# A change to a kernel

A Trainium2 kernel in raw Bass. Each change is traced through the code before it is run; then its result is given, and at the end why.

## The inputs

From the reference program:

~~~python
D_MODEL = 1024
BATCH = 1
SEQ = 256
DEPTH = 2
DEC_BATCH = 8
DEC_SEQ = 8
PAST_LEN = 2048
PAGE_SIZE = 128
GM_WIDTH = 1024
GM_GROUPS = 4
GM_GROUP_DIM = GM_WIDTH // GM_GROUPS
GM_CHUNK = 128
HG_HEADS = 8
HG_DK = 128
HG_DV = 128
HG_WIDTH = HG_HEADS * HG_DK
HG_CHUNK = 64
D_FF = 2816
N_EXPERTS = 8
TOP_K = 2
D_FF_EXPERT = 2816
N_DENSE = (DEPTH + 1) // 2
N_MOE = DEPTH // 2
IN_COLS = 2 * GM_WIDTH + 4 * HG_WIDTH + 2 * D_MODEL
EPS = 1e-6
kernel_name = "hybrid_gmlp_hgrn2_decoder_step"
_drawn_inputs = setup_inputs
def setup_inputs(seed: int = 0) -> dict:
    key = jax.random.key(seed)
    ks = jax.random.split(key, 40)
    nrm = lambda k, shape, s: jax.random.normal(k, shape, jnp.float32) * s
    d = D_MODEL
    return {
        "x_prompt": nrm(ks[0], (BATCH, SEQ, d), 1.0),
        "x_sample": nrm(ks[1], (DEC_BATCH, DEC_SEQ, d), 1.0),
        "c_prompt": nrm(ks[2], (BATCH, d), 1.0),
        "c_sample": nrm(ks[3], (DEC_BATCH, d), 1.0),
        "state_hgrn": nrm(ks[4], (DEPTH, DEC_BATCH, HG_HEADS, HG_DK, HG_DV), 0.5),
        "w_in": nrm(ks[5], (DEPTH, d, IN_COLS), d ** -0.5),
        "gm_ln_w": 1.0 + nrm(ks[6], (DEPTH, GM_WIDTH), 0.02),
        "gm_ln_b": nrm(ks[7], (DEPTH, GM_WIDTH), 0.02),
        "gm_ws": nrm(ks[8], (DEPTH, GM_GROUPS, GM_CHUNK, GM_CHUNK), GM_CHUNK ** -0.5),
        "gm_bs": 1.0 + nrm(ks[9], (DEPTH, GM_GROUPS, GM_CHUNK), 0.02),
        "hg_lb_raw": nrm(ks[10], (DEPTH, HG_WIDTH), 0.5),
        "hg_norm_w": 1.0 + nrm(ks[11], (DEPTH, HG_DV), 0.02),
        "w_branch_a": nrm(ks[12], (DEPTH, GM_WIDTH, d), GM_WIDTH ** -0.5),
        "w_branch_b": nrm(ks[13], (DEPTH, HG_WIDTH, d), HG_WIDTH ** -0.5),
        "w_out": nrm(ks[14], (DEPTH, d, d), d ** -0.5),
        "w_ada": nrm(ks[15], (DEPTH, d, 6 * d), 0.5 * d ** -0.5),
        "b_ada": nrm(ks[16], (DEPTH, 6 * d), 0.02),
        "norm_pre_mix": 1.0 + nrm(ks[17], (DEPTH, d), 0.02),
        "norm_post_mix": 1.0 + nrm(ks[18], (DEPTH, d), 0.02),
        "norm_pre_ffn": 1.0 + nrm(ks[19], (DEPTH, d), 0.02),
        "norm_post_ffn": 1.0 + nrm(ks[20], (DEPTH, d), 0.02),
        "w_ffn_gate": nrm(ks[21], (N_DENSE, d, D_FF), d ** -0.5),
        "w_ffn_up": nrm(ks[22], (N_DENSE, d, D_FF), d ** -0.5),
        "w_ffn_down": nrm(ks[23], (N_DENSE, D_FF, d), D_FF ** -0.5),
        "w_router": nrm(ks[24], (N_MOE, d, N_EXPERTS), d ** -0.5),
        "b_router": nrm(ks[25], (N_MOE, N_EXPERTS), 0.01),
        "w_exp_gate": nrm(ks[26], (N_MOE, N_EXPERTS, d, D_FF_EXPERT), d ** -0.5),
        "w_exp_up": nrm(ks[27], (N_MOE, N_EXPERTS, d, D_FF_EXPERT), d ** -0.5),
        "w_exp_down": nrm(ks[28], (N_MOE, N_EXPERTS, D_FF_EXPERT, d), D_FF_EXPERT ** -0.5),
    }
def setup_inputs(seed=0):
    import zlib
    import numpy as np
    out = dict(_drawn_inputs(seed))
    spreads = {}
    factors = {'gm_ln_w': 7.736,
     'gm_ln_b': 8.885,
     'gm_bs': 10.394,
     'hg_norm_w': 3.793,
     'norm_post_mix': 2.731,
     'norm_post_ffn': 3.095,
     'b_router': 2.852}
    for name, (base, spread) in spreads.items():
        noise = np.random.default_rng([zlib.crc32(name.encode()), seed]).standard_normal(out[name].shape)
        drawn = base * np.exp(spread * noise) if base else spread * noise
        out[name] = __import__('jax').numpy.asarray(drawn.astype(out[name].dtype))
    for name, factor in factors.items():
        out[name] = (out[name] * factor).astype(out[name].dtype)
    return out
~~~

## The kernel

This version passes the check below. Parts that the changes do not touch are left out, as marked.

~~~python
from contextlib import ExitStack
import numpy as np
import concourse.bass as bass
from concourse import mybir
F32 = mybir.dt.float32
F32R = mybir.dt.float32r
I32 = mybir.dt.int32
U8 = mybir.dt.uint8
U32 = mybir.dt.uint32
ALU = mybir.AluOpType
ACT = mybir.ActivationFunctionType
AX = mybir.AxisListType
P = 128
D = 1024
KD = D // P
TP = 256
NS, LS = 8, 8
TS = NS * LS
T = TP + TS
SEQS = 1 + NS
TT = 3
# ... lines 22 to 24 left out
KF = FF // P
NE = 8
# ... lines 27 to 31 left out
EXTRA = 4
JOBS = NE + EXTRA
GROUPS = [(0, 512), (1024, 512), (2048, 384)]
GPAIRS = KD * len(GROUPS)
PAIRS = GPAIRS + KF // 2
HI_RING, RAW_RING = 5, 7
TQ = T // 4
AHEAD = 2
def side_units():
# ... lines 41 to 48 left out
    for p in range(PAIRS):
        plan[p] = [(number + i, what, k) for i, (what, k) in enumerate(units[p])]
        number += len(units[p])
    return plan, number
SIDE, JAUX = side_units()
assert JAUX % 2 == 0
FILLS = {28: 0, 30: 1}
HM_TILES = (2, 0, 1)
HM_BANKS = ((4, 5, 6), (2, 1, 4))
TABLE_PAIRS = {17: 0, 20: 1, 22: 2, 25: 3, 28: 4}
# ... lines 59 to 64 stand in the diff
TURNED = {tile_at(k)[0]: s for units in SIDE.values() for s, what, k in units if what == "turn"}
PARTS = ["f", "q", "v", "i", "u", "g", "A", "ga", "gb", "B", "O"]
COL = {"u": 0, "v": 1024, "q": 2048, "f": 3072, "i": 4096, "g": 5120, "ga": 6144, "gb": 7168}
RIDES = {("ga", 0): [(0, "o", 0), (9, "norm", 0)],
         ("ga", 1): [(0, "o", 1), (4, "within", 0), (9, "norm", 1)],
         ("ga", 2): [(0, "o", 2), (4, "read", 0), (9, "norm", 2), (10, "step", 0), (12, "step", 1)],
         ("ga", 3): [(0, "o", 3), (4, "read", 1), (9, "norm", 3), (10, "step", 2), (12, "step", 3)],
         ("gb", 0): [(0, "read", 2), (4, "step", 4), (6, "step", 5), (8, "read", 3), (12, "step", 6), (14, "step", 7)],
         ("gb", 1): [(0, "read", 4), (4, "step", 8), (6, "step", 9), (8, "read", 5), (12, "step", 10), (14, "step", 11)],
         ("gb", 2): [(0, "read", 6), (4, "read", 7), (8, "spread", 0), (9, "spread", 1), (10, "step", 12), (12, "step", 13),
                     (14, "spread", 2), (15, "spread", 3)],
         ("gb", 3): [(1, "norm", 4), (6, "step", 14), (10, "step", 15)]}
# ... lines 77 to 86 left out
SH1, SC1, G1, SH2, SC2, G2 = range(6)
# ... lines 88 to 147 left out
class Seen:
    def __init__(self, eng):
        self.eng, self.n = eng, {}
    def next(self, sem):
        self.n[id(sem)] = self.n.get(id(sem), 0) + 1
        self.eng.wait_ge(sem, self.n[id(sem)])
# ... lines 154 to 157 left out
    def step(self, ins, sem):
        ins.then_inc(sem, 1)
        self.next(sem)
def build(nc, a, out):
    ctx = ExitStack()
    with ctx:
        sems = {}
        def sem(name):
            if name not in sems:
                sems[name] = ctx.enter_context(nc.semaphore(name))
            return sems[name]
        low = (nc.sbuf_base + 31) // 32 * 32
        def at(name, shape, dt, offset):
            return nc.alloc_sbuf_tensor_at(name, shape, dt, offset=low + offset, align_bytes=16)
        RING = 0
        O_X = 73728
        O_H1 = O_X + 10240
# ... lines 175 to 179 left out
        O_I = O_K + 10240
        O_V = O_I + 12288
        O_A = O_V + 12288
# ... lines 183 to 194 left out
        X = at("x", [P, KD, T], F32, O_X)
# ... lines 196 to 223 left out
        SA = at("sa", [P, KD, T], F32, O_A)
# ... lines 225 to 229 left out
        XTM = at("xtm", [P, TT, D], F32, O_I)
# ... lines 231 to 240 left out
        O_R = RING + 8 * D * RAW_RING
# ... lines 242 to 247 left out
        SG = at("sg", [P, 2, 512], F32, O_R + 2560)
        YEL = at("yel", [P, D], F32R, O_R + 6656)
        YEH = at("yeh", [P, D], F32R, O_R + 10752)
        PTS = at("pts", [P, T], F32R, O_R + 14848)
# ... lines 252 to 257 stand in the diff
        S1 = at("s1", [P, TT, NE], F32, R0 + 320)
        S2 = at("s2", [P, TT, NE], F32, R0 + 416)
        SEL = at("sel", [P, TT, NE], F32, R0 + 512)
        WT = at("wt", [P, TT, NE], F32, R0 + 608)
        PR = at("pr", [P, TT, 4], F32, R0 + 704)
        POS = at("pos", [P, TT, NE], F32, R0 + 768)
        CNT = at("cnt", [P, 8, NE], F32, R0 + 864)
        POSJ = at("posj", [P, TT, JOBS + 1], F32, R0 + 1184)
        WJ = at("wj", [P, TT, JOBS + 1], F32, R0 + 1376)
        OH = at("oh", [P, 3, EXTRA, NE], F32, O_H1 + 16384)
        JT = at("jt", [P, EXTRA, TT, NE], F32, O_H1 + 16768)
        PRE = at("pre", [P, 3, 16], F32, O_H1 + 17152)
        JR = at("jr", [P, EXTRA, TT], F32, O_H1 + 17344)
        XI = at("xi", [1, 8], I32, R0 + 1824)
        XF = at("xf", [P, 8], F32, R0 + 1856)
        o = O_M
        CF = at("cf", [P, C_N], F32, o)
        CSF = at("csf", [P, KD, SEQS], F32, o + 7952)
        ROOT1 = at("root1", [P, 1], F32, o + 8288)
        EPST = at("epst", [P, 1], F32, o + 8304)
        MARK = at("mark", [P, 7], F32, o + 8320)
        CM = at("cm", [P, 8, P], U8, o + 2112)
        ONESR = at("ones", [P, P], F32R, o + 3136)
        ONES = ONESR[:, :].bitcast(F32)
        MOD = at("mod", [P, ADA_SLOTS * KD, SEQS], F32, o + 3648)
# ... lines 283 to 288 left out
        AM = at("am", [P, KD, SEQS], F32, o + 12512)
# ... lines 290 to 302 left out
        PS = ctx.enter_context(nc.psum_tensor("ps", [P, 8, 512], F32))
        ident = CF[:, C_ID:C_ID + P]
# ... lines 305 to 319 left out
        sq_made, sq_used, ms_made, std_made = sem("sq_made"), sem("sq_used"), sem("ms_made"), sem("std_made")
        dve_step = sem("dve_step")
        x_ready = sem("x_ready")
# ... lines 323 to 326 left out
        m_aux_in, m_aux_out, p_made, gt_hi = sem("m_aux_in"), sem("m_aux_out"), sem("p_made"), sem("gt_hi")
        m_tile, xe_in, xe_out, y_hi = sem("m_tile"), sem("xe_in"), sem("xe_out"), sem("y_hi")
        xe_hi, idx_made, xg_in, hd_stored = sem("xe_hi"), sem("idx_made"), sem("xg_in"), sem("hd_stored")
# ... lines 330 to 347 left out
        def _(sp):
# ... lines 349 to 352 left out
            def load_unit(n):
# ... lines 354 to 371 left out
                if n >= RAW_UNITS:
                    sp.wait_ge(unit_used, n - RAW_UNITS + 1)
# ... lines 374 to 376 left out
            for n in range(len(UNITS)):
                load_unit(n)
                for s in range(3):
                    first = last[s] + RAW_UNITS - 1
                    if n == first and s != 1:
                        sp.wait_ge(sem("on_made"), s // 2 + 1)
# ... lines 383 to 385 left out
            def load_job(job, e, first=False):
# ... lines 387 to 389 left out
                for n in range(PAIRS):
                    if not (first and n < RAW_RING):
                        sp.wait_ge(m_used, job * PAIRS + (n - RAW_RING + 1))
# ... lines 393 to 401 left out
                    if first and n == RAW_RING - 1:
                        for i, t in enumerate(HM_TILES):
                            rows = P if t < 2 else TS
                            sp.wait_ge(sem("hm0_out"), i + 1)
                            sp.wait_ge(sem("hm1_out"), i + 1)
                            sp.dma_start(HD[1 + P * t:1 + P * t + rows, :], HMF[0:rows, t, :]).then_inc(hd_stored, 16)
            sp.wait_ge(unit_used, len(UNITS))
            sp.wait_ge(psum_out, CHUNKS)
            load_job(0, 0, first=True)
            with sp.Fori(1, NE) as job:
                load_job(job, job)
            sp.wait_ge(sem("routed"), 1)
            extra = sp.value_load(XI[0:1, 4:5], min_val=0, max_val=EXTRA)
            with sp.Fori(0, EXTRA) as k:
# ... lines 416 to 429 stand in the diff
            V = nc.vector
            made_lo = [0]
            def lo_until(n):
# ... lines 433 to 439 left out
            def modulation(g, bank=7):
                see.next(turned)
# ... lines 442 to 453 left out
            def pause_turned(s):
                modulation(PAUSE_GROUPS[s])
# ... lines 456 to 463 left out
            def st(ins):
                see.step(ins, dve_step)
            def v3(t):
                return t[:, 0:KD * T].rearrange("p (k t) -> p k t", k=KD)
            nsq = [0]
            def stats_dve(n, size, tiles, rows=P):
                nsq[0] += tiles
                dve.wait_ge(sq_used, nsq[0])
# ... lines 472 to 474 left out
                see.step(V.reciprocal(RSTD[0:rows, 0:n], RST[0:rows, 0:n]), dve_step if rows == P else sem("heads_rstd"))
            def rstd_dve(bank, lows=None):
                nsq[0] += KD
                see.next(std_made)
                V.reciprocal(RSTD[:, 0:TQ], RST[:, 0:TQ]).then_inc(sem("recip_made"), 1)
                if lows is not None:
                    lo_until(lows)
                see.next(sem("rstd_spread"))
                return PS[:, bank, 0:T]
            def seq(m):
                return m[:, :, 1:SEQS].unsqueeze(3).broadcast_to([P, m.shape[1], NS, LS])
            def samples(t):
                return t[:, :, TP:T].rearrange("p k (s t) -> p k s t", s=NS)
# ... lines 488 to 533 left out
            def gate_dve(l, w, kind):
                g = mod_tile(l, kind)
                dve.wait_ge(ada_made, made_group(l, kind))
                see.step(V.tensor_tensor(AM[:, :, :], MOD[:, g:g + KD, :],
                                         VEC[:, 1, w + 8 * l:w + 8 * l + 8].unsqueeze(2).broadcast_to([P, KD, SEQS]),
                                         ALU.mult), sem("gate_made"))
            def gated(d):
                return see.note(V.tensor_scalar(SA[:, d, 0:TP], SA[:, d, 0:TP], AM[:, d, 0:1], None, ALU.mult), dve_step)
# ... lines 542 to 549 left out
            def post_norm_dve(c=None):
                rb = rstd_dve(4)
                made = []
                for q in range(5):
                    s, p = slice(2 * q, 2 * q + 2), slice(2 * q - 2, 2 * q)
                    if q == 3 and c is not None:
                        dve.wait_ge(psum_out, c + 1)
                        dve.wait_ge(dve_step, gated_samples(3))
                    if q < 4:
                        made.append(see.note(V.tensor_tensor(SA[:, s, :], SA[:, s, :], over_k(rb, 2),
                                                             ALU.mult), dve_step))
                    if q:
                        dve.wait_ge(dve_step, made[q - 1])
                        V.tensor_tensor(X[:, p, :], X[:, p, :], SA[:, p, :], ALU.add).then_inc(x_ready, 2)
                        see.n[id(x_ready)] = see.n.get(id(x_ready), 0) + 2
# ... lines 565 to 936 left out
            def m_lo_part(job, n):
                w = 4 * GROUPS[n % PAIRS // KD][1] if n % PAIRS < GPAIRS else 2 * D
                dve.wait_ge(m_hi, job * PAIRS + (n + 1))
                V.tensor_tensor(MLO[:, n % RAW_RING, 0:w], MRAW[:, n % RAW_RING, 0:w],
                                MHI[:, n % HI_RING, 0:w].bitcast(F32), ALU.subtract).then_inc(m_lo, 1)
# ... lines 942 to 946 left out
            def picked(src):
                see.step(V.tensor_copy(IW[:, :], src), sem("iw_made"))
# ... lines 949 to 953 left out
            for i in range(TT):
                dve.wait_ge(sem("hm_in"), i + 1)
                V.tensor_copy(*hm_unit(i, 0)).then_inc(sem("hm0_out"), 1)
            st(V.memset(LG[:, :, :], 0.0))
            dve.wait_ge(sem("wr_in"), 32)
            see.next(sem("lg_in"))
# ... lines 960 to 974 left out
            see.step(V.memset(SEL[TS:P, 2, :], 0.0), sem("sel_made"))
# ... lines 976 to 980 left out
            see.next(sem("top_exp"))
# ... lines 982 to 987 left out
            see.next(sem("pos_in"))
# ... lines 989 to 994 left out
            V.tensor_copy(WJ[:, :, 0:NE], WT[:, :, :])
            V.memset(POSJ[:, :, JOBS:], -1.0)
            st(V.memset(WJ[:, :, JOBS:], 0.0))
# ... lines 998 to 1012 stand in the diff
                else:
                    st(V.tensor_copy(XF[:, 4:5], CNT[:, 5, NE - 1:NE]))
                    V.tensor_copy(XI[0:1, 0:5], XF[0:1, 0:5]).then_inc(sem("routed"), 1)
                    see.next(sem("routed"))
# ... lines 1017 to 1035 left out
            def extra_slots():
# ... lines 1037 to 1040 left out
                st(V.tensor_reduce(JR[:, :, :], JT[:, :, :, :], AX.X, ALU.add))
                st(V.tensor_scalar(POSJ[:, :, NE:NE + EXTRA].rearrange("p t k -> p k t"), JR[:, :, :], -1.0, None, ALU.add))
            def extra_weights():
                n = [P, EXTRA, TT, NE]
                st(V.tensor_tensor(JT[:, :, :, :], WT[:, :, :].unsqueeze(1).broadcast_to(n),
                                   OH[:, 0].unsqueeze(2).broadcast_to(n), ALU.mult))
                st(V.tensor_reduce(JR[:, :, :], JT[:, :, :, :], AX.X, ALU.add))
                V.tensor_copy(WJ[:, :, NE:NE + EXTRA].rearrange("p t k -> p k t"), JR[:, :, :])
                st(V.tensor_tensor(OH[:, 2], OH[:, 0], CF[:, C_IOTA8:C_IOTA8 + 8].unsqueeze(1).broadcast_to([P, EXTRA, NE]),
# ... lines 1050 to 1055 stand in the diff
                        for i in range(2):
                            dve.wait_ge(gate_out, job * 6 + (2 * (p // KD) + i + 1))
                            if i == 0:
                                dve.wait_ge(m_tile, job * 9 + (3 * (p // KD) + 2))
                            else:
                                dve.wait_ge(m_used, job * PAIRS + (p + 1))
                            V.tensor_tensor(SG[:, i, 0:w], SG[:, i, 0:w],
                                            PS[:, GROUP_BANKS[p // KD][2 * i + 1], 0:w], ALU.mult)\
                                .then_inc(prod_made, 1)
                    if p == PAIRS - 1:
                        for h in range(2):
                            dve.wait_ge(y_hi, job * 2 + (h + 1))
                            ins = V.scalar_tensor_tensor(YEL[:, 512 * h:512 * h + 512], PS[:, DOWN_BANKS[h], :], SW[:, 0:1],
# ... lines 1069 to 1076 stand in the diff
                        dve.wait_ge(y_made, job + 1)
                        V.tensor_copy(SW[:, :], IW[:, 0:1])
                    if p - 1 in FILLS:
                        low_fill(FILLS[p - 1], job * 2 + (2 + FILLS[p - 1]))
                    for s, what, k in SIDE[p]:
                        bank = 4 + s % 2
                        if what == "combine":
                            dve.wait_ge(m_aux_in, job * JAUX + (s + 1))
                            V.tensor_tensor(SA[:, k, :], SA[:, k, :], PS[:, bank, 0:T], ALU.add)\
                                .then_inc(m_aux_out, 1)
                        elif what == "turn":
                            f0, nf = tile_at(k)
                            dve.wait_ge(gt_hi, job * 6 + (k + 1))
                            V.tensor_tensor(GTL[:, f0:f0 + nf, :],
                                            PS[:, bank, 0:nf * P].rearrange("p (k n) -> p k n", k=nf),
                                            GTH[:, f0:f0 + nf, :].bitcast(F32), ALU.subtract)\
                                .then_inc(m_aux_out, 1)
                        elif what == "place":
                            dve.wait_ge(m_aux_in, job * JAUX + (s + 1))
                            V.tensor_copy(PTS[:, :], PS[:, bank, 0:T]).then_inc(m_aux_out, 1)
                        else:
                            dve.wait_ge(m_aux_in, job * JAUX + (s + 1))
                            V.tensor_copy(IW[:, :], PS[:, bank, 0:2]).then_inc(m_aux_out, 1)
                            dve.wait_ge(m_aux_out, job * JAUX + (AHEAD + s + 1))
# ... lines 1101 to 1109 left out
            extra = dve.value_load(XI[0:1, 4:5], min_val=0, max_val=EXTRA)
            with dve.Fori(0, EXTRA) as k:
                with dve.If(k < extra):
                    job_dve(k + NE)
# ... lines 1114 to 1136 stand in the diff
            A = nc.scalar
            made_hi = [0]
            def hi_until(n):
                while made_hi[0] < min(n, len(SPLIT)):
# ... lines 1141 to 1145 left out
                    A.activation(WHI[:, h % HI_UNITS, 0:w], RAW[:, u % RAW_UNITS, 0:w], ACT.Copy).then_inc(hi_made, 1)
                    made_hi[0] += 1
            def rows_done(at_):
                if at_ in ROWS_AT and ROWS_AT[at_][1] == KD - 2:
                    act.wait_ge(unit_used, ROWS_AT[at_][2] + 2)
                    A.activation(ROWS[:, :], PS[:, 7, 0:CW], ACT.Copy).then_inc(rows_out, 1)
# ... lines 1152 to 1154 left out
            nsq = [0]
            def square(src):
                if nsq[0] >= 4:
                    act.wait_ge(sq_used, nsq[0] - 3)
                A.activation(square_slot(nsq[0]), src, ACT.Square).then_inc(sq_made, 1)
                nsq[0] += 1
            def root(n, rows=P):
                see.next(ms_made)
                A.activation(RST[0:rows, 0:n], RST[0:rows, 0:n], ACT.Sqrt).then_inc(std_made, 1)
            def root_quarters():
                act.wait_ge(sq_used, nsq[0])
                A.activation(RST[:, 0:TQ], PS[:, 6, 0:TQ], ACT.Sqrt, bias=EPST[:, 0:1], scale=1.0 / D).then_inc(std_made, 1)
            def out_chunk(c, k):
# ... lines 1168 to 1173 left out
                if k < 3:
                    A.activation(SA[:, 2 * k:2 * k + 2, :], PS[:, 2 * j:2 * j + 2, 0:T], ACT.Copy).then_inc(psum_out, 1)
                else:
                    see.next(sem("gate_made"))
                    root_quarters()
                    for m in range(2):
                        A.activation(SA[:, 2 * k + m, 0:TP], PS[:, 2 * j + m, 0:TP], ACT.Copy,
                                     scale=AM[:, 2 * k + m, 0:1])
# ... lines 1182 to 1184 left out
            def pause_rows(s):
                act.wait_ge(sem("pause_made"), 2 * s + 2)
                A.activation(ROWSP[:, :], PS[:, 7, 0:CW], ACT.Copy).then_inc(rows_out, 1)
            def square_x(number):
                for d in range(KD):
                    if number:
                        act.wait_ge(x_ready, KD * (number - 1) + d + 1)
# ... lines 1192 to 1228 left out
            for i in range(4):
# ... lines 1230 to 1234 left out
                for d in range(2 * i, 2 * i + 2):
                    see.next(sem("xr_made"))
                    A.activation(v3(H1H)[:, d, 0:TP], HT[:, d, 0:TP], ACT.Identity,
                                 bias=MOD[:, mod_tile(0, SH1) + d, 0:1]).then_inc(sem("h_hi"), 1)
            hi_until(HI_UNITS)
            for l in range(DEPTH):
# ... lines 1241 to 1311 left out
                def alone(n):
                    if n >= 3:
                        act.wait_ge(aux_out, mark["st", l, n - 3])
                    A.activation(IM[:, n % 3, :], IT[:, 2, 512 * (n % 2):512 * (n % 2) + 512], ACT.Copy,
                                 scale=CF[:, C_SEQ + n // 2:C_SEQ + n // 2 + 1]).then_inc(sem("im_made"), 1)
# ... lines 1317 to 1334 left out
                for k in range(4):
# ... lines 1336 to 1344 left out
                    if k == 3:
                        act.wait_ge(sem("on_made"), l + 1)
                        act.wait_ge(aux_out, mark["spread", l, 3])
                        for d in range(0, KD, 2):
                            A.activation(v3(H1H)[:, d:d + 2, :], HT[:, d:d + 2, :], ACT.Copy).then_inc(sem("h_hi"), 1)
# ... lines 1350 to 1353 left out
                for k in range(4):
# ... lines 1355 to 1358 left out
                    A.activation(v3(H2H)[:, 2 * k:2 * k + 2, :], SA[:, 2 * k:2 * k + 2, :],
                                 ACT.Copy).then_inc(sem("merged_hi"), 1)
# ... lines 1361 to 1366 left out
                if l == 0:
                    pause_rows(0)
                    states_stored(act, 0)
                    for i in range(11):
                        for j in range(2):
# ... lines 1372 to 1375 left out
                            A.activation(T1[:, j], banks(j), (ACT.Silu, ACT.Copy)[j]).then_inc(psum_out, 1)
                            hi_next(c)
                        act.wait_ge(sem("ffn_prod"), i + 1)
                        A.activation(PRH[:, 2 * i:2 * i + 2, :], T2[:, :, :], ACT.Copy).then_inc(sem("ffn_hi"), 1)
# ... lines 1380 to 1386 left out
            def m_hi_part(job, n):
                w = 4 * GROUPS[n % PAIRS // KD][1] if n % PAIRS < GPAIRS else 2 * D
                act.wait_ge(m_raw[n % RAW_RING], job * (32 * (PAIRS // RAW_RING)) + 32 * (n // RAW_RING + 1))
                if n >= HI_RING:
                    act.wait_ge(m_used, job * PAIRS + (n - HI_RING + 1))
                A.activation(MHI[:, n % HI_RING, 0:w], MRAW[:, n % RAW_RING, 0:w], ACT.Copy).then_inc(m_hi, 1)
            def gathered(k, number):
                act.wait_ge(xe_in, number + 1)
                A.activation(XEH[:, 4 * k:4 * k + 4, :],
                             PS[:, FILL_BANKS[k], :].rearrange("p (k n) -> p k n", k=4), ACT.Copy).then_inc(xe_hi, 1)
            for i in range(TT):
                act.wait_ge(sem("hm_in"), TT + i + 1)
                A.activation(*hm_unit(i, 1), ACT.Copy).then_inc(sem("hm1_out"), 1)
            pause_rows(2)
            see.next(sem("top_made"))
# ... lines 1402 to 1412 stand in the diff
                        w = GROUPS[p // KD][1]
                        for i in range(2):
                            act.wait_ge(m_tile, job * 9 + (3 * (p // KD) + 1 + 2 * i))
                            A.activation(SG[:, i, 0:w], PS[:, GROUP_BANKS[p // KD][2 * i], 0:w],
                                         ACT.Silu).then_inc(gate_out, 1)
                    if p == PAIRS - 1:
                        act.wait_ge(m_used, job * PAIRS + PAIRS)
# ... lines 1420 to 1427 stand in the diff
                            f0, nf = tile_at(k)
                            act.wait_ge(m_aux_in, job * JAUX + (s + 1))
                            A.activation(GTH[:, f0:f0 + nf, :],
                                         PS[:, 4 + s % 2, 0:nf * P].rearrange("p (k n) -> p k n", k=nf), ACT.Copy)\
# ... lines 1432 to 1434 left out
            with act.Fori(0, NE) as job:
                job_act(job)
            act.wait_ge(sem("routed"), 1)
            extra = act.value_load(XI[0:1, 4:5], min_val=0, max_val=EXTRA)
# ... lines 1439 to 1452 stand in the diff
            small = sem("small_in")
            pool.dma_start(CF[:, :], a["const_f"]).then_inc(small, 16)
            vec = sem("vec_in")
            pool.dma_start(VR[0:96, 0, :], a["b_ada"].rearrange("l (j p) -> (l j) p", p=P)).then_inc(vec, 16)
            for n, k in enumerate(("norm_pre_mix", "norm_post_mix", "norm_pre_ffn", "norm_post_ffn", "hg_lb_raw")):
# ... lines 1458 to 1460 left out
            pool.memset(ONES[:, :], 1.0).then_inc(sem("ones_set"), 1)
            see.step(pool.memset(MARK[:, :], 0.0), sem("mark_zero"))
            pool.memset(MARK[:, 3:4], 1.0).then_inc(sem("mark_set"), 1)
            pool.memset(EPST[:, :], EPS).then_inc(sem("eps_set"), 1)
# ... lines 1465 to 1470 left out
            see.next(sem("mask_made"))
            for l in range(DEPTH):
# ... lines 1473 to 1476 left out
                pool.dma_start(LNW[:, :], a["gm_ln_w"][l:l + 1, :].broadcast_to([P, D])).then_inc(sem("ln_in"), 16)
                pool.dma_start(LNB[:, :], a["gm_ln_b"][l:l + 1, :].broadcast_to([P, D])).then_inc(sem("ln_in"), 16)
                pool.dma_start(WSR[:, :, :], a["gm_ws"][l].rearrange("g t s -> t g s")).then_inc(ws_in, 16)
                pool.dma_start(WSRR[:, :, :], a["gm_ws_r"][l].rearrange("g t s -> t g s")).then_inc(ws_in, 16)
                see.next(sem("wsrs_zero"))
# ... lines 1482 to 1484 left out
                if l:
                    pool.wait_ge(x_ready, 2 * KD)
                see.step(pool.memset(BGS[:, :], 0.0), sem("bs_zero"))
                for g in range(G4):
# ... lines 1489 to 1492 left out
                    pool.dma_start(BGS[32 * g:32 * g + 2, TP:T].rearrange("p (s t) -> p s t", s=NS),
                                   row[:, 0:LS].unsqueeze(1).broadcast_to([2, NS, LS])).then_inc(bs_in, 16)
                see.step(pool.memset(IT[TS:P, 2, :], 0.0), sem("it_zero"))
# ... lines 1496 to 1500 left out
                see.next(sem("v_ready"))
                pool.dma_start(out["v"][l].rearrange("s t d -> (s t) d"), VT[0:TS, 2, :]).then_inc(sem("v_stored"), 16)
                pool.wait_ge(sem("level_made"), 8 * l + 2)
                see.step(pool.memset(KTM[TS:P, 2, :], 0.0), sem("ktm_zero"))
# ... lines 1505 to 1517 left out
                pool.dma_start(out["sp"][l, 0].rearrange("h k v -> k h v"), ST[:, 1]).then_inc(sem("sp_stored"), 16)
# ... lines 1519 to 1546 left out
        def _(pe):
# ... lines 1548 to 1555 left out
            def stat(first, last, n=T, src=None):
# ... lines 1557 to 1564 left out
                else:
                    for c in range(4):
                        ins = M.matmul(PS[32 * c:32 * c + 32, 6, 0:TQ], ONES[:, 0:32],
                                       square_slot(counts["sq"] - 1)[:, c * TQ:(c + 1) * TQ], start=first, stop=last,
                                       skip_group_check=True)
                ins.then_inc(sq_used, 1)
            def spread_rstd(bank):
                counts["spread"] += 1
                pe.wait_ge(sem("recip_made"), counts["spread"])
                for c in range(4):
                    ins = M.matmul(PS[:, bank, c * TQ:(c + 1) * TQ],
                                   CF[:, C_ID + 32 * c:C_ID + 32 * c + 1].broadcast_to([P, P]), RSTD[:, 0:TQ],
                                   start=True, stop=True, skip_group_check=True)
                ins.then_inc(sem("rstd_spread"), 1)
# ... lines 1579 to 1586 left out
            def warm(n, bank):
                for _ in range(n):
                    M.matmul(PS[:, bank, 0:T], ONES[:, :], CF[:, 0:T], start=True, stop=True)
            def stats(tiles=range(KD)):
                for k in tiles:
                    stat(k == 0, k == KD - 1)
# ... lines 1593 to 1658 left out
            def tokens(parts, l):
                def one(c, j, n):
# ... lines 1661 to 1664 left out
                    for part in range(2):
# ... lines 1666 to 1673 left out
                        for k in range(4 * part, 4 * part + 4):
                            M.matmul(place(2), both(k), w[0][:, k % 4 * CW:(k % 4 + 1) * CW], start=(k == 0), stop=False,
                                     skip_group_check=True)
# ... lines 1677 to 1730 left out
            for l in range(DEPTH):
# ... lines 1732 to 1743 left out
                def scores(units):
                    for k in range(units):
                        b = aux()
                        for h in range(4 if k < 4 else 8):
                            if k < 4:
                                hh, t0, n = 4 * (k % 2) + h, P * (k // 2), P
                            else:
                                hh, t0, n = h, TP, TS
# ... lines 1752 to 1796 left out
                for k in range(4):
# ... lines 1798 to 1805 left out
                    for m in range(2):
# ... lines 1807 to 1809 left out
                        M.matmul(o_[:, 0:T], ONESR[32 * g:32 * g + 2, :], BGSR[32 * g:32 * g + 2, :], start=True, stop=False,
                                 skip_group_check=True)
                        M.matmul(o_[:, 0:P], VT[:, 0, s], WST[:, g, :], start=False, stop=False, skip_group_check=True)
                        M.matmul(o_[:, P:TP], VT[:, 1, s], WSTR[:, g, :], start=False, stop=False, skip_group_check=True)
                        ins = M.matmul(o_[:, TP:T], VT[0:TS, 2, s], WSS[:, g, :], start=False, stop=True,
                                       skip_group_check=True)
# ... lines 1816 to 1970 left out
            def hm(i, h):
                t = HM_TILES[i]
                n, t0 = (P if t < 2 else TS), P * t
# ... lines 1974 to 1991 left out
            for i in range(TT):
                if i == 2:
                    pe.wait_ge(sem("hm0_out"), 1)
# ... lines 1995 to 1999 left out
            for e in range(TT):
                ins = M.matmul(PS[:, 1, 8 * e + 8:32].rearrange("p (t e) -> p t e", e=NE), ONES[:, :],
                               SEL[:, e:e + 1, :].broadcast_to([P, TT - e, NE]), start=False, stop=(e == TT - 1),
                               skip_group_check=True)
# ... lines 2004 to 2006 left out
            def fill(k):
                for d in range(4):
                    s = slice((4 * k + d) * P, (4 * k + d + 1) * P)
                    ins = M.transpose(PS[:, FILL_BANKS[k], d * P:(d + 1) * P], XG[:, s], ident)
# ... lines 2011 to 2015 left out
            def combine(d, bank):
                o_, s = PS[:, bank, 0:T], slice(d * P, (d + 1) * P)
                M.matmul(o_, YEH[:, s], PTS[:, :], start=True, stop=False)
# ... lines 2019 to 2030 stand in the diff
                    return MHI[:, p % HI_RING, :], MLO[:, p % RAW_RING, :]
                def lo_ready(p):
                    pe.wait_ge(m_lo, job * PAIRS + (p + 1))
                def gate_up(p, halves):
                    g, k, w = p // KD, p % KD, GROUPS[p // KD][1]
                    hi_, lo_ = pair(p)
                    for i in halves:
                        for j in range(2):
                            s = slice((2 * j + i) * w, (2 * j + i + 1) * w)
# ... lines 2040 to 2051 left out
                for p in range(PAIRS):
                    pe.wait_ge(m_hi, job * PAIRS + (p + 1))
# ... lines 2054 to 2067 left out
                    else:
                        kfs = range(2 * (p - GPAIRS), 2 * (p - GPAIRS) + 2)
                        for kf in kfs:
                            if kf == 0:
                                pe.wait_ge(prod_made, job * 6 + 4)
                            if kf in TURNED:
                                pe.wait_ge(m_aux_out, job * JAUX + (AHEAD + 1 + TURNED[kf]))
# ... lines 2075 to 2086 left out
                    for s, what, k in SIDE[p]:
                        bank = 4 + s % 2
                        pe.wait_ge(m_aux_out, job * JAUX + (AHEAD + s - 1))
# ... lines 2090 to 2102 left out
                        ins.then_inc(m_aux_in, 1)
# ... lines 2104 to 2109 left out
                job_pe(job)
            pe.wait_ge(sem("routed"), 1)
            extra = pe.value_load(XI[0:1, 4:5], min_val=0, max_val=EXTRA)
            with pe.Fori(0, EXTRA) as k:
# ... lines 2114 to 2134 stand in the diff
          "b_router", "w_exp_gate", "w_exp_up", "w_exp_down"]
OUTPUTS = {"yp": (1, TP, D), "ys": (NS, LS, D), "sp": (DEPTH, 1, HEADS, P, P), "ss": (DEPTH, NS, HEADS, P, P),
           "v": (DEPTH, NS, LS, D)}
def kernel(**inputs):
# ... lines 2139 to 2155 left out
~~~

## The check

Each version is built for the chip and then run in the instruction-level simulator with its race detector on. The run must end, and the outputs must be finite and agree with the reference within bounds. A version can fail by a data race, a semaphore race, a deadlock, NaN or inf, wrong values, a read of memory that it has not written, or a refusal by the build. The simulator fills memory that was never written with NaN and refuses most reads of bytes that still belong to an earlier tile.

## Change 1, to the kernel above

~~~diff
--- before.py
+++ after.py
@@ -59,6 +59,10 @@
 GROUP_BANKS = [(0, 1, 2, 3), (6, 7, 2, 3), (0, 1, 6, 7)]
 DOWN_BANKS = (2, 3)
 FILL_BANKS = (6, 7)
+GT_BANKS = ((2, 3), (5, 1))
+Z_BANKS = ((0, 1), (4, 5), (6, 7))
+XT_BANKS = ((2, 3), (0, 1), (4, 5))
+LAST_TILES = [(t, h) for t in range(3) for h in range(2)]
 def tile_at(t):
     c0, w = GROUPS[t // 2]
     return (c0 + w * (t % 2)) // P, w // P
@@ -252,6 +256,11 @@
         SPARE = at("spare", [P, 1], F32, O_R + 2304)
         R0 = O_R + 320
         LG = at("lg", [P, TT, NE], F32, R0)
+        ZS = at("zs", [P, 2, TT], F32, R0)
+        ZT = at("zt", [P, TT], F32, R0 + 32)
+        GT = at("gt", [P, 2, D], F32, O_H1)
+        ZQ = at("zq", [P, 6, 512], F32, RING + 24 * D)
+        GE = at("ge", [P, KD, TS], F32, O_H1 + 8192)
         TOPV = at("topv", [P, TT, 8], F32, R0 + 96)
         TOPI = at("topi", [P, TT, 8], U32, R0 + 192)
         TOPF = at("topf", [P, TT, 2], F32, R0 + 288)
@@ -416,14 +425,16 @@
                 with sp.If(k < extra):
                     e = sp.value_load(XI[0:1, bass.ds(k, 1)], min_val=0, max_val=NE - 1)
                     load_job(k + NE, e)
-            for n in range(HI_RING):
+            for n in range(HI_RING - 2):
                 sp.wait_ge(m_used, extra * PAIRS + (NE * PAIRS + n - RAW_RING + 1))
                 for j in range(2):
                     sp.dma_start(MRAW[:, n, D * j:D * (j + 1)], wg[0, 0:P, 0:D]).then_inc(m_raw[n], 16)
+            for t in range(2):
+                sp.wait_ge(sem("y_out"), 2 * t + 2)
+                sp.dma_start(out["yp"][0, P * t:P * t + P, :], XTM[:, t, :]).then_inc(sem("y_stored"), 16)
             sp.wait_ge(sem("y_out"), 2 * TT)
-            sp.dma_start(out["yp"][0].rearrange("(t p) d -> p t d", p=P), XTM[:, 0:2, :]).then_inc(sem("y_stored"), 16)
             sp.dma_start(out["ys"].rearrange("s t d -> (s t) d"), XTM[0:TS, 2, :]).then_inc(sem("y_stored"), 16)
-            sp.wait_ge(sem("y_stored"), 32)
+            sp.wait_ge(sem("y_stored"), 48)
         @block.vector
         def _(dve):
             see = Seen(dve)
@@ -998,15 +1009,16 @@
             choose(0)
             dve.wait_ge(sem("pick_in"), 1)
             picked(PS[:, 0, 0:2])
+            pause_turned(2)
+            gate_dve(1, 48, G2)
+            dve.wait_ge(hd_stored, 16 * TT)
+            V.tensor_copy(GE[:, :, :].rearrange("p k (s t) -> p k s t", s=NS), seq(AM)).then_inc(sem("ge_made"), 1)
             m_lo_part(0, 0)
             m_lo_part(0, 1)
-            pause_turned(2)
             for k in range(2):
                 low_fill(k, k)
             dve.wait_ge(m_aux_out, 2)
             V.memset(SW[:, :], 0.0).then_inc(y_made, 1)
-            m_lo_part(0, 2)
-            m_lo_part(0, 3)
             def tables(part):
                 if part < 4:
                     (first_table, owners, extra_slots, extra_weights)[part]()
@@ -1050,6 +1062,8 @@
                                    ALU.mult))
                 st(V.tensor_reduce(XF[:, 0:EXTRA], OH[:, 2], AX.X, ALU.add))
             def job_dve(job, first=False):
+                m_lo_part(job, 2)
+                m_lo_part(job, 3)
                 for p in range(PAIRS):
                     if p < GPAIRS and p % KD == KD - 1:
                         w = GROUPS[p // KD][1]
@@ -1069,8 +1083,7 @@
                                                          YEH[:, 512 * h:512 * h + 512].bitcast(F32),
                                                          ALU.mult, ALU.subtract)
                         ins.then_inc(y_made, 1)
-                        m_lo_part(job, p + HI_RING - 2)
-                    if p != PAIRS - 2:
+                    if p < PAIRS - 2:
                         m_lo_part(job, p + HI_RING - 1)
                     if p == 0:
                         dve.wait_ge(sem("iw_made"), 1)
@@ -1114,23 +1127,23 @@
             dve.wait_ge(m_aux_out, extra * JAUX + (NE * JAUX + AHEAD))
             dve.wait_ge(xe_out, extra * 2 + (NE * 2 + 2))
             V.tensor_copy(SPARE[:, 0:1], SW[:, :]).then_inc(idx_made, EXTRA)
-            gate_dve(1, 48, G2)
-            sq0 = nsq[0]
-            for d in range(KD):
-                dve.wait_ge(m_aux_in, extra * JAUX + (NE * JAUX + d + 1))
-                V.tensor_tensor(SA[:, d, :], SA[:, d, :], PS[:, 4 + d % 2, 0:T], ALU.add).then_inc(m_aux_out, 1)
-                if d >= 2:
-                    dve.wait_ge(sq_made, sq0 + d - 1)
-                    gated(d - 2)
-            for d in range(KD - 2, KD):
-                dve.wait_ge(sq_made, sq0 + d + 1)
-                gated(d)
-            st(V.tensor_tensor(samples(SA), samples(SA), seq(AM), ALU.mult))
-            post_norm_dve()
-            for t in range(TT):
-                dve.wait_ge(sem("y_in"), TT + t + 1)
+            see.step(V.memset(ZS[:, :, :], 0.0), sem("zs_zero"))
+            dve.wait_ge(sem("gt_out"), 4)
+            for i, (t, h) in enumerate(LAST_TILES):
+                n, g = (P, 0) if t < 2 else (TS, 1)
+                dve.wait_ge(sem("z_squared"), i + 1)
+                V.tensor_tensor(XTM[0:n, t, 512 * h:512 * h + 512], PS[0:n, Z_BANKS[t][h], :],
+                                GT[0:n, g, 512 * h:512 * h + 512], ALU.mult).then_inc(sem("z_gated"), 1)
+            see.step(V.tensor_tensor(ZT[:, :], ZS[:, 0, :], ZS[:, 1, :], ALU.add), sem("z_summed"))
+            see.next(sem("z_root"))
+            st(V.reciprocal(ZT[:, :], ZT[:, :]))
+            dve.wait_ge(sem("z_gated"), len(LAST_TILES))
+            for t, h in LAST_TILES:
                 n = P if t < 2 else TS
-                V.tensor_copy(XTM[0:n, t, 512:1024], PS[0:n, 4 + t, :]).then_inc(sem("y_out"), 1)
+                see.next(sem("xt_in"))
+                V.scalar_tensor_tensor(XTM[0:n, t, 512 * h:512 * h + 512], XTM[0:n, t, 512 * h:512 * h + 512],
+                                       ZT[0:n, t:t + 1], PS[0:n, XT_BANKS[t][h], :], ALU.mult, ALU.add)\
+                    .then_inc(sem("y_out"), 1)
         @block.scalar
         def _(act):
             see = Seen(act)
@@ -1402,11 +1415,18 @@
             A.activation(PR[:, :, 0:1], PR[:, :, 0:1], ACT.Exp).then_inc(sem("top_exp"), 1)
             for n in range(3):
                 m_hi_part(0, n)
+            act.wait_ge(hd_stored, 16 * TT)
+            act.wait_ge(sem("gt_in"), 1)
+            for g in range(2):
+                for h in range(2):
+                    n = (P, TS)[g]
+                    A.activation(GT[0:n, g, 512 * h:512 * h + 512], PS[0:n, GT_BANKS[g][h], :], ACT.Copy)\
+                        .then_inc(sem("gt_out"), 1)
             for k in range(2):
                 gathered(k, k)
-            for n in range(3, HI_RING):
-                m_hi_part(0, n)
             def job_act(job):
+                m_hi_part(job, 3)
+                m_hi_part(job, 4)
                 A.activation(SPARE[:, 0:1], ONES[:, 0:1], ACT.Silu)
                 for p in range(PAIRS):
                     if p < GPAIRS and p % KD == KD - 1:
@@ -1420,8 +1440,7 @@
                         for h in range(2):
                             A.activation(YEH[:, 512 * h:512 * h + 512], PS[:, DOWN_BANKS[h], :], ACT.Copy,
                                          scale=SW[:, 0:1]).then_inc(y_hi, 1)
-                        m_hi_part(job, p + HI_RING - 1)
-                    if p != PAIRS - 2:
+                    if p < PAIRS - 2:
                         m_hi_part(job, p + HI_RING)
                     for s, what, k in SIDE[p]:
                         if what == "turn":
@@ -1439,14 +1458,15 @@
             with act.Fori(0, EXTRA) as k:
                 with act.If(k < extra):
                     job_act(k + NE)
-            for d in range(KD):
-                act.wait_ge(m_aux_out, extra * JAUX + (NE * JAUX + AHEAD + d + 1))
-                square(SA[:, d, :])
-            root_quarters()
-            for t in range(TT):
+            A.activation(ROOT1[:, :], ONES[:, 0:1], ACT.Sqrt)
+            see.next(sem("zs_zero"))
+            for i, (t, h) in enumerate(LAST_TILES):
                 n = P if t < 2 else TS
-                act.wait_ge(sem("y_in"), t + 1)
-                A.activation(XTM[0:n, t, 0:512], PS[0:n, (0, 1, 3)[t], :], ACT.Copy).then_inc(sem("y_out"), 1)
+                act.wait_ge(sem("z_in"), i + 1)
+                A.activation(ZQ[0:n, i, :], PS[0:n, Z_BANKS[t][h], :], ACT.Square, accum_out=ZS[0:n, h, t:t + 1])\
+                    .then_inc(sem("z_squared"), 1)
+            see.next(sem("z_summed"))
+            A.activation(ZT[:, :], ZT[:, :], ACT.Sqrt, bias=EPST[:, 0:1], scale=1.0 / D).then_inc(sem("z_root"), 1)
         @block.gpsimd
         def _(pool):
             see = Seen(pool)
@@ -2019,12 +2039,22 @@
                 return M.matmul(o_, YEL[:, s], PTS[:, :], start=False, stop=True)
             pe.wait_ge(p_made, 1)
             pick(PS[:, 0, 0:2]).then_inc(sem("pick_in"), 1)
-            warm(8, 3)
+            pe.wait_ge(sem("gate_made"), 4)
+            pe.wait_ge(sem("ge_made"), 1)
+            pe.wait_ge(sem("hm0_out"), TT)
+            for g in range(2):
+                for d in range(KD):
+                    gate = GE[:, d, :] if g else AM[:, d, 0:1].broadcast_to([P, P])
+                    ins = M.matmul(PS[0:(P, TS)[g], GT_BANKS[g][d // 4], d % 4 * P:(d % 4 + 1) * P], gate, ident,
+                                   start=True, stop=True, skip_group_check=True)
+            ins.then_inc(sem("gt_in"), 1)
+            warm(3, 4)
             pe.wait_ge(xg_in, 16)
             for k in range(2):
                 if k:
                     pe.wait_ge(ada_made, len(ADA_GROUPS))
                 fill(k)
+            pe.wait_ge(sem("gt_out"), 4)
             def job_pe(job):
                 pe.wait_ge(xe_out, job * 2 + 2)
                 def pair(p):
@@ -2114,21 +2144,26 @@
                 with pe.If(k < extra):
                     job_pe(k + NE)
             pe.wait_ge(xe_out, extra * 2 + (NE * 2 + 2))
-            warm(4, 7)
+            pe.wait_ge(m_aux_out, extra * JAUX + (NE * JAUX + AHEAD))
+            for t, h in LAST_TILES:
+                n, t0 = (P if t < 2 else TS), P * t
+                for d in range(4):
+                    M.matmul(PS[0:n, Z_BANKS[t][h], d * P:(d + 1) * P], SA[:, 4 * h + d, t0:t0 + n], ident,
+                             start=(d == 0), stop=False, skip_group_check=True)
             pe.wait_ge(y_made, extra + (NE + 1))
-            for d in range(KD):
-                pe.wait_ge(m_aux_out, extra * JAUX + (NE * JAUX + AHEAD + d - 1))
-                combine(d, 4 + d % 2).then_inc(m_aux_in, 1)
-            stats()
-            spread_rstd(4)
-            warm(13, 7)
-            for h in range(2):
-                pe.wait_ge(x_ready, 3 * KD + 4 * h + 4)
-                for t in range(TT):
-                    b, n, t0 = (4 + t if h else (0, 1, 3)[t]), (P if t < 2 else TS), P * t
-                    for d in range(4):
-                        ins = M.transpose(PS[0:n, b, d * P:(d + 1) * P], X[:, 4 * h + d, t0:t0 + n], ident)
-                    ins.then_inc(sem("y_in"), 1)
+            for t, h in LAST_TILES:
+                n, t0, s = (P if t < 2 else TS), P * t, slice(512 * h, 512 * h + 512)
+                M.matmul(PS[0:n, Z_BANKS[t][h], :], PTS[:, t0:t0 + n], YEH[:, s], start=False, stop=False,
+                         skip_group_check=True)
+                M.matmul(PS[0:n, Z_BANKS[t][h], :], PTS[:, t0:t0 + n], YEL[:, s], start=False, stop=True,
+                         skip_group_check=True).then_inc(sem("z_in"), 1)
+            for i, (t, h) in enumerate(LAST_TILES):
+                n, t0 = (P if t < 2 else TS), P * t
+                if t:
+                    pe.wait_ge(sem("z_gated"), i - 1)
+                for d in range(4):
+                    ins = M.transpose(PS[0:n, XT_BANKS[t][h], d * P:(d + 1) * P], X[:, 4 * h + d, t0:t0 + n], ident)
+                ins.then_inc(sem("xt_in"), 1)
 INPUTS = ["x_prompt", "x_sample", "c_prompt", "c_sample", "state_hgrn", "w_in", "gm_ln_w", "gm_ln_b", "gm_ws", "gm_bs",
           "hg_lb_raw", "hg_norm_w", "w_branch_a", "w_branch_b", "w_out", "w_ada", "b_ada", "norm_pre_mix",
           "norm_post_mix", "norm_pre_ffn", "norm_post_ffn", "w_ffn_gate", "w_ffn_up", "w_ffn_down", "w_router",
~~~

### Trace

Step 1. Hunks in order.
- Constants: `GT_BANKS`, `Z_BANKS`, `XT_BANKS`, `LAST_TILES`.
- SBUF: `ZS`, `ZT` over `LG`; `GT`, `GE` at `O_H1`; `ZQ` at `RING + 24 * D`.
- SP: three closing dummy loads instead of five; stores split by token tile; `y_stored` to 48.
- DVE start: `pause_turned(2)`, `gate_dve(1, 48, G2)` and the `GE` copy come early; lo units 2 and 3 move into `job_dve`.
- DVE and ACT jobs: look-ahead stops at `p < PAIRS - 2`.
- DVE tail: token-major gate, root and final add, on `z_*` and `xt_in`.
- ACT: `GT` copies; hi units 3 and 4 move into `job_act`; squares with `accum_out`.
- PE: gate matmuls, `warm(3, 4)`, `gt_out` wait; tail with Z groups and X transposes.

Step 2. Do the hi counts still close? KF = 22, so PAIRS = 24 + 11 = 35. ACT prefills 0, 1, 2. A job issues 3, 4, then p + 5 for p = 0..32, meaning 5..37. That is 35 increments, and 35..37 are the next job's 0..2. The next job starts at 3. The old `p + HI_RING - 1` at p = 34 produced 38, the unit now issued at job start. The sequence is unbroken.

Step 3. `m_hi_part(job, 3)` has n < `HI_RING`, so it skips the `m_used` wait. Does it overwrite `MHI` slot 3 while PE reads the previous job's unit 33? At p = 34 ACT has executed `act.wait_ge(m_used, job * PAIRS + PAIRS)`, covering all 35 units. Slots 3 and 4 are free.

Step 4. Lo counts: prefill 0, 1; a job does 2, 3, then p + 4 for p = 0..32, up to 36. Again 35. `MLO` slot 2 last held unit 30. Unit 2 waits for `m_hi` at job*35 + 3, made by the previous job's unit 37, which waited for 33 uses. Unit 3 waits for the following hi, which comes after the full `m_used` wait. Middle trip p = 16 makes lo 20 in slot 6, behind hi 20's wait for 16 uses; the earlier slot user was 13. Sound.

Step 5. Closing loads: after the last job the surplus is hi 0, 1, 2 and lo 0, 1. Hi 37 waits for `m_raw[2]` at job*160 + 32*6, supplied by the third dummy load. Slots 3 and 4 need none. SP's waits on `m_used`, 274 to 276 plus 35 per extra job, are reachable. No deadlock here.

Step 6. `ZQ` spans ring bytes 24576 to 36864. A `MRAW` slot is 8192 bytes, so it lies in slots 3 and 4. Could a load or a lo read still touch them? Loads now stop at slot 2 (bytes below 24576). DVE's last reads precede its last `y_made`; PE waits `y_made` before any `z_in`; ACT writes `ZQ` after `z_in`. Ordered.

Step 7. Start-up circularity. DVE `picked` needs `pick_in`, which PE issues before its new `gate_made` wait. `gate_made` reaches 4 with one gate call for each of the two gates of each layer, as the old tail call did. DVE's `hd_stored` wait needs SP, which sends the stores after its seventh raw load and after `hm0_out` and `hm1_out`, both incremented earlier. The PE work behind `turned` for pause 2 is not printed; the lines between pick and fill show none there, so it appears to come earlier. ACT's `gt_in` wait depends on PE, whose gate matmuls wait for DVE's `gate_made` and `ge_made`; then gathers follow. PE's fill and DVE's `low_fill` come afterwards. No cycle appears.

Step 8. Are `GE` and `GT` written over live data? `GT` takes 8192 bytes from `O_H1`, `GE` the next 2048. Both writers wait `hd_stored` 48. `OH` begins at 16384. Who else occupies the first 10240 bytes during jobs is in left-out declarations; no printed line reuses them. The `GE` copy has [P, 8, 8, 8] on both sides and reads `AM` after the stepped gate wait.

Step 9. Gate banks 2, 3, 5, 1. `HM_BANKS` used 5, 2 and 1. PE waits `ge_made`; DVE had waited for HD stores, and SP for both hm drains, so those reads are finished. Bank 1's routing counts were consumed before DVE's later stepped instructions. Each matmul computes lhsT.T @ ident: a broadcast `AM` column gives `AM[feature]` in all 128 token rows; `GE` gives 64 rows. Each region gets one start matmul, so cleared bits lose no partial sum. `gt_out` 4 precedes job use. `warm(3, 4)` touches bank 4 while ACT reads 2, 3, 5, 1.

Step 10. The Z accumulation. Does d = 1..3 with start false add stale data? d = 0 clears the whole bank in the quadrants written, so the later columns are clear and overwrite, as the Trainium skill's PSUM page describes. `YEH` and `YEL` then add over all 512 columns with the bits set. For t = 2, 64 rows make two whole quadrants. The operand swap gives PTS transposed times YE, the same combine in token order. `SA` and `PTS` are complete by the new full `m_aux_out` wait, `YEH` and `YEL` by `y_made`.

Step 11. Banks before Z: 0, 1, 6, 7 held group products, 4 and 5 side work, 6 and 7 fills. The final `m_aux_out` and `xe_out` waits cover their readers. Banks 2 and 3 held down sums, read before `y_made`, so XT tile 0 may use them.

Step 12. XT reuse: i = 2 writes bank 0 and waits `z_gated` 1, tile index 0. i = 3 writes bank 1 and waits 2. i = 4 writes bank 4, needs index 2 done, and waits 3. i = 5 writes bank 5 and waits 4. DVE's gating waits `z_squared` i + 1, so ACT has left each bank too. No collision.

Step 13. Tail values. Squares are ungated, summed per half in `ZS`; the `ZS` memset covers the 64 unused rows of tile 2, and ACT waits `zs_zero`. ZT becomes sqrt(sum/1024 + eps), then reciprocal. The gate includes the norm weight, matching the old scale after rms. Final STT is gated z times rstd plus X, with one PSUM tensor input. `XTM` reads wait `z_gated` 6. Whether the `z_squared` increment sits behind the accumulator write depends on the builder; no printed line breaks it.

Step 14. Is `LG` dead under `ZS`? Routing precedes all jobs. Stores: `y_out` 2, 4, 6 match DVE's order of t, h; three DMAs give 48. The tile stores read disjoint rows of `XTM` from those still being written.

Step 15. Forecast: all counts, banks and values close. The riskiest new access is the unguarded `m_hi_part(job, 3)` write into `MHI`, closed by `act.wait_ge(m_used, job * PAIRS + PAIRS)`. The residual doubt is the unseen occupancy at `O_H1`. A pass is expected.

Verdict before the run: it passes the check (chance of passing: 84 in 100).

### Result

The version passed the check. It also gave the right result on a Trainium2 chip.

## Why change 1 passed

A near version failed with a data race:

~~~text
PsumBankConflict: PSUM bank conflict (core 0): Activation READ(ps) and the earlier DVE READ(ps) both use PSUM bank 0, partitions 0-31, and nothing orders them: the earlier instruction is DVE instruction #1663 and engine Activation is only synchronized with DVE instructions through #1662.
Prior Instruction I-4420 : DVE TensorTensor wait:S[z_in]>=1 out=[dt.float32@xtm_108_set:[[3072, 128], [1, 512]]] in=[dt.float32@ps_set:[[4096, 128], [1, 512]], dt.float32@gt_133_set:[[2048, 128], [1, 512]]] op=AluOpType.mult  update:S[z_gated]++1
[cut]
~~~

From that version to this one:

~~~diff
--- before.py
+++ after.py
@@ -260,4 +260,5 @@
         ZT = at("zt", [P, TT], F32, R0 + 32)
         GT = at("gt", [P, 2, D], F32, O_H1)
+        ZQ = at("zq", [P, 6, 512], F32, RING + 24 * D)
         GE = at("ge", [P, KD, TS], F32, O_H1 + 8192)
         TOPV = at("topv", [P, TT, 8], F32, R0 + 96)
@@ -1129,10 +1130,9 @@
             see.step(V.memset(ZS[:, :, :], 0.0), sem("zs_zero"))
             dve.wait_ge(sem("gt_out"), 4)
-            for t, h in LAST_TILES:
+            for i, (t, h) in enumerate(LAST_TILES):
                 n, g = (P, 0) if t < 2 else (TS, 1)
-                see.next(sem("z_in"))
+                dve.wait_ge(sem("z_squared"), i + 1)
                 V.tensor_tensor(XTM[0:n, t, 512 * h:512 * h + 512], PS[0:n, Z_BANKS[t][h], :],
                                 GT[0:n, g, 512 * h:512 * h + 512], ALU.mult).then_inc(sem("z_gated"), 1)
-            dve.wait_ge(sem("z_squared"), len(LAST_TILES))
             see.step(V.tensor_tensor(ZT[:, :], ZS[:, 0, :], ZS[:, 1, :], ALU.add), sem("z_summed"))
             see.next(sem("z_root"))
@@ -1464,5 +1464,5 @@
                 n = P if t < 2 else TS
                 act.wait_ge(sem("z_in"), i + 1)
-                A.activation(SG[0:n, h, :], PS[0:n, Z_BANKS[t][h], :], ACT.Square, accum_out=ZS[0:n, h, t:t + 1])\
+                A.activation(ZQ[0:n, i, :], PS[0:n, Z_BANKS[t][h], :], ACT.Square, accum_out=ZS[0:n, h, t:t + 1])\
                     .then_inc(sem("z_squared"), 1)
             see.next(sem("z_summed"))
@@ -2162,5 +2162,4 @@
                 if t:
                     pe.wait_ge(sem("z_gated"), i - 1)
-                    pe.wait_ge(sem("z_squared"), i - 1)
                 for d in range(4):
                     ins = M.transpose(PS[0:n, XT_BANKS[t][h], d * P:(d + 1) * P], X[:, 4 * h + d, t0:t0 + n], ident)
~~~

In the tail, both ACT and DVE read each Z bank: ACT squares `PS[0:n, Z_BANKS[t][h], :]`, and DVE multiplies the same bank by `GT`. `dve.wait_ge(sem("z_squared"), i + 1)` keeps them apart. ACT's square for tile i waits `z_in` at i + 1 and carries the `z_squared` increment, so DVE opens the bank only after ACT's read has completed.

The near version had `see.next(sem("z_in"))` there. One PE increment then released both readers, and nothing ordered them. Its message shows exactly that: DVE TensorTensor I-4420, `wait:S[z_in]>=1`, against an Activation READ, both on bank 0, partitions 0-31. That is the first tile, since `Z_BANKS[0][0]` is 0. The rule comes from the message and from the PSUM page of the Trainium skill: two engines on one bank and quadrant collide, reads against reads included.

The same wait covers PE's reuse of banks 0, 1, 4 and 5 for the X transposes. Each `z_gated` now implies the matching `z_squared`, so PE can drop its own `pe.wait_ge(sem("z_squared"), i - 1)` and keep `z_gated` alone. By that page the near version's overlap can also give errors and wrong reads on a chip; not run.

The trace in hindsight. Step 12 decided it: "DVE's gating waits z_squared i + 1, so ACT has left each bank too". It used this for the XT reuse, however, and never examined the simultaneous ACT and DVE reads as a risk of their own. Step 15 instead ranked the `m_hi_part(job, 3)` write as riskiest.

Step 14's reason "Routing precedes all jobs" is too broad: `TABLE_PAIRS` places the tables at pairs 17 to 28, and SP, ACT and PE first await `routed` after the `NE` jobs. Its conclusion stands, because DVE's last reads of `LG`, in `max_index`, are stepped with a wait on `dve_step` before the first job, and DVE's `ZS` memset follows every job in DVE's program. Recounted: 2 + 33 = 35 hi and lo units per job, SP waits 274 to 276, `ZQ` bytes 24576 to 36864, and reuse waits 1, 2, 3, 4.

Steps 7, 8 and 9 rested partly on left-out lines: the `turned` source, the occupants of `O_H1`, and the readers of bank 1. The clean simulator run settles these for the checker, as it does step 13's doubt about the accumulator write. The chip run shows only a right result.

To carry over. When a change makes ScalarE and VectorE both read one PSUM result, check that one reader waits for the other's completion, directly or through a wait that implies it: a shared wait on the matmul's semaphore leaves two reads of one bank and quadrant unordered.
